# A change to a kernel

A Trainium2 kernel in Tile. Each change is traced through the code before it is run; then its result is given, and at the end why.

## The inputs

From the reference program:

~~~python
D_MODEL = 1024
BATCH = 1
SEQ = 512
DEPTH = 2
GRID_W = 64
CTX_LEN = 256
N_MIXERS = 2
NORM_EPS = 1e-6
DN_QK_HEADS = 8
DN_V_HEADS = 16
DN_HEAD_K = 128
DN_HEAD_V = 128
DN_KEY_DIM = DN_QK_HEADS * DN_HEAD_K
DN_VAL_DIM = DN_V_HEADS * DN_HEAD_V
DN_CONV_DIM = 2 * DN_KEY_DIM + DN_VAL_DIM
DN_CONV_K = 5
DN_CHUNK = 64
DN_IN_DIM = DN_CONV_DIM + DN_VAL_DIM + 4 * DN_V_HEADS
DT_MIN = 0.001
DT_MAX = 0.1
ATT_Q_HEADS = 8
ATT_KV_HEADS = 2
ATT_HEAD_DIM = 128
ATT_Q_DIM = ATT_Q_HEADS * ATT_HEAD_DIM
ATT_KV_DIM = ATT_KV_HEADS * ATT_HEAD_DIM
ATT_IN_DIM = ATT_Q_DIM + 2 * ATT_KV_DIM + ATT_Q_DIM
ATT_BLOCK = 128
ROPE_THETA = 10000.0
N_DN_LAYERS = (DEPTH + N_MIXERS - 1) // N_MIXERS
N_ATT_LAYERS = DEPTH // N_MIXERS
F32 = jnp.float32
EPS = 1e-6
MLSTM_HEADS = 8
MLSTM_DQK = 64
MLSTM_DV = 64
MLSTM_CONV = 3
MLSTM_CHUNK = 64
DIFF_HEADS = 4
DIFF_DQK = 64
DIFF_DV = 128
ROPE_BASE = 10000.0
Q_BLOCK = 128
CONV_WIDTH = 31
D_FF = 2816
N_EXPERTS = 8
TOP_K = 2
D_FF_EXPERT = 2816
def setup_inputs(seed=0):
    out = dict(first_inputs(seed))
    for name, value in second_inputs(seed + 1).items():
        if name != "x":
            out[name + "_2"] = value
    return out
def setup_inputs(seed=0):
    import zlib
    import numpy as np
    out = dict(_drawn_inputs(seed))
    spreads = {}
    factors = {'norm_g': 3.468,
     'dn_o_norm_g': 4.094,
     'att_q_norm_g': 8.0,
     'att_k_norm_g': 8.0,
     'l0_mix_pre_g_2': 2.915,
     'l0_mlstm_norm_g_2': 4.206,
     'l0_lambda_q1_2': 3.847,
     'l0_lambda_k1_2': 6.176,
     'l0_diff_norm_g_2': 3.562,
     'l1_mix_pre_g_2': 2.953,
     'l1_mix_post_g_2': 3.311,
     'l1_conv_pw1_b_2': 5.184,
     'l1_conv_dw_b_2': 2.845,
     'l1_conv_ln_b_2': 5.838,
     'l1_conv_pw2_b_2': 4.157,
     'l1_ffn_post_g_2': 4.355}
    for name, (base, spread) in spreads.items():
        noise = np.random.default_rng([zlib.crc32(name.encode()), seed]).standard_normal(out[name].shape)
        drawn = base * np.exp(spread * noise) if base else spread * noise
        out[name] = jnp.asarray(drawn.astype(out[name].dtype))
    for name, factor in factors.items():
        out[name] = (out[name] * factor).astype(out[name].dtype)
    return out
~~~

## The kernel

This version passes the check below. Parts that the changes do not touch are left out, as marked.

~~~python
import math
from contextlib import ExitStack
import numpy as np
import concourse.bass as bass
import concourse.tile as tile
from concourse import mybir
F32 = mybir.dt.float32
F32R = mybir.dt.float32r
I32 = mybir.dt.int32
AF = mybir.ActivationFunctionType
OP = mybir.AluOpType
AX = mybir.AxisListType
PSUM = bass.MemoryType.PSUM
# ... lines 14 to 22 left out
WPR, WPB, TAIL = 2, 4, 4
# ... lines 24 to 42 left out
    return max(n for (used, _), n in best.items() if used == 1024)
# ... lines 44 to 82 left out
    same = h[:, None] == h[None, :]
# ... lines 84 to 165 left out
    def tile(self, shape, dt, name):
        i = self.n[name]
        self.n[name] = i ^ 1
        return self.pools[i // 4].tile(shape, dt, name=f"bank{i}")
class Kern:
    def __init__(self, tc, I, out, cpk, vpk, cols_v):
        self.tc, self.nc, self.I, self.out = tc, tc.nc, I, out
        self.cpk, self.vpk, self.vc = cpk, vpk, cols_v
        self.ct = {}
        self.es = ExitStack()
# ... lines 176 to 193 left out
    def copy(self, eng, out, in_, scale=None):
# ... lines 195 to 209 left out
    def bcast_row(self, vec, n):
        return bass.AP(tensor=vec.tensor, offset=vec.offset, ap=[[0, 128], [1, n]])
    def setup(self):
        nc, tc, es = self.nc, self.tc, self.es
        self.cp = es.enter_context(tc.tile_pool(name="consts", bufs=1))
# ... lines 215 to 268 left out
        I = self.I
# ... lines 270 to 272 left out
        I = self.I
# ... lines 274 to 276 left out
        I = self.I
# ... lines 278 to 280 left out
    def mods_beside(self, es, bufs):
        mp = es.enter_context(self.tc.tile_pool(name="sm", bufs=1, side="right"))
# ... lines 283 to 285 left out
    def gate_tile(self, pool, key, name):
        t = pool.tile([128, 1024], F32, name=name, bufs=1)
        self.nc.sync.dma_start(t, self.bcast_row(self.gd[key], 1024))
        return t
    def norm_T(self, pool, ps, src, rs, A, Bv, hi, lo, names=("ntr", "ntr"), xn=None):
# ... lines 291 to 293 left out
        nc.scalar.activation(xn, src, AF.Copy, scale=rs)
# ... lines 295 to 313 left out
    def phase_mods0(self):
# ... lines 315 to 322 left out
        self.gd = {}
        for k in ("ada0_2_0", "ada0_2_1", "ada1_2_0", "l0_2_0", "l0_5_0", "l1_2_0", "l1_3_0", "l1_4_0", "l1_5_0"):
            self.gd[k] = self.dram.tile([1, 1024], F32, name="gd_" + k)
# ... lines 326 to 338 left out
    def phase_dn_in(self):
        nc, tc, I = self.nc, self.tc, self.I
# ... lines 341 to 357 left out
        with tc.tile_pool(name="m0", bufs=2) as mp, tc.tile_pool(name="m0p", bufs=2, space=PSUM) as mps:
            full = mp.tile([128, 8, 768], F32, name="xt_", bufs=1)
            for t in range(6):
                xt = mp.tile([128, 1024], F32, name="xt", bufs=4)
                src = I["ctx"][0, t * 128:(t + 1) * 128] if t < 2 else I["x"][0, (t - 2) * 128:(t - 1) * 128]
                nc.scalar.dma_start(xt, src)
                rs = self.tok_norm(mp, xt, "rs0")
# ... lines 365 to 371 left out
            for _ in self.mods(mp, mps, "ada0", I["ada_w"][0], (0, 1024, 512, 1536), self.v("ada_b")[:, 0:24], I["ada_b"][0], {}, 2):
# ... lines 373 to 386 left out
        with tc.tile_pool(name="inps1", bufs=1, space=PSUM) as ps1, tc.tile_pool(name="hot", bufs=1) as hp:
# ... lines 388 to 397 left out
            nc.scalar.activation(st[:, 0:512], self.sps[0], AF.Copy)
# ... lines 399 to 406 left out
    def dn_proj(self, c0, kind):
# ... lines 408 to 424 left out
        if kind == "ab":
            sb = cv.tile([128, 768], F32, name="y")
            self.mirror(sb[64:128], pb[64:128], pa[64:128], AF.Copy)
# ... lines 428 to 437 left out
        xp = self.xps[hd % 2]
        nc.scalar.activation(xp[:, 262:774], pa, AF.Copy)
        nc.scalar.activation(xp[:, 2:258], pb, AF.Copy)
        tap = self.v("dn_conv").rearrange("p (h t) -> p h t", t=5)[:, hd, :]
        acc = cv.tile([128, 772], F32, name="acc")
        nc.scalar.activation(acc, xp[:, 0:772], AF.Copy, scale=tap[:, 0:1])
        for d in range(1, 5):
            if kind == "v" and d > 4 - VP:
                term = cv.tile([128, 772], F32, name="term")
                nc.scalar.activation(term, xp[:, d:d + 772], AF.Copy, scale=tap[:, d:d + 1])
# ... lines 448 to 473 left out
    def phase_dn_gates(self):
        nc, tc, I = self.nc, self.tc, self.I
        dp = self.dnp
        t = lambda n, sh: dp.tile(sh, F32, name=n)
        with tc.tile_pool(name="gt", bufs=1) as gp, tc.tile_pool(name="gtp", bufs=1, space=PSUM) as ps:
            al = gp.tile([128, 32], F32, name="al")
            dtb = gp.tile([128, 32], F32, name="dtb")
            nc.sync.dma_start(al, self.bcast_row(I["dn_a_log"], 32))
            nc.sync.dma_start(dtb, self.bcast_row(I["dn_dt_bias"], 32))
# ... lines 483 to 518 left out
            self.egc = t("egc", [128, 2, 6, 16])
            self.kd = t("kd", [128, 2, 6, 16])
            self.gl = t("gl", [128, 2, 2, 6, 16])
            for s in range(2):
# ... lines 523 to 526 left out
                nc.scalar.activation(f(self.egc[:, s]), p1, AF.Exp)
                nc.vector.tensor_scalar(self.negegc[:, s], self.egc[:, s], -1.0, None, op0=OP.mult)
# ... lines 529 to 536 left out
    def phase_dn_T(self):
        nc, tc = self.nc, self.tc
        self.asp = self.dram.tile([2, 6, 128, 2, 16, 64], F32, name="asp")
        es = ExitStack()
        with es:
            ps = es.enter_context(tc.tile_pool(name="tps", bufs=1, space=PSUM))
            usp = self.dram.tile([2, 6, 128, 16, 64], F32, name="usp")
            v4 = lambda a: a.rearrange("p (h t) j -> p h t j", t=2)
            ea = ExitStack()
            ta = ea.enter_context(tc.tile_pool(name="ta", bufs=1))
            As = [ta.tile([96, 2, 4, 16, 16], F32, name=f"A{s}") for s in range(2)]
            with tc.tile_pool(name="tu", bufs=1) as tu, tc.tile_pool(name="t1", bufs=2) as t2:
                Us = [tu.tile([128, 96, 16], F32, name=f"U{s}") for s in range(2)]
                for m in range(6):
# ... lines 551 to 554 left out
                    for b in range(2):
# ... lines 556 to 563 left out
                        for s in range(2):
# ... lines 565 to 573 left out
                            at = t2.tile([128, 8, 64], F32, name="at")
# ... lines 575 to 579 left out
                            for hd in range(0 if (b + s) % 2 < UW else 8):
                                nc.scalar.activation(U[:, hd], D[:, hd], AF.Copy, scale=self.W[:, s, m, 8 * b + hd:8 * b + hd + 1])
# ... lines 582 to 619 left out
            ea.close()
# ... lines 621 to 623 left out
            for s in range(2):
# ... lines 625 to 627 left out
                for q in range(4):
# ... lines 629 to 632 left out
                    for e, nm in ((0, "mev"), (1, "mod")):
                        self.copy("av"[e], Zb[:, :, 16 * e + 4 * q:16 * e + 4 * q + 4], pv, scale=self.c(nm)[:, 0:1])
# ... lines 635 to 682 left out
            for _ in rest:
                pass
    def phase_dn_scan(self, O):
        nc, tc = self.nc, self.tc
        with ExitStack() as es:
            ps = es.enter_context(tc.tile_pool(name="sps", bufs=2, space=PSUM))
            pe = es.enter_context(tc.tile_pool(name="spe", bufs=1, space=PSUM))
# ... lines 690 to 693 left out
            s2 = es.enter_context(tc.tile_pool(name="s2", bufs=2))
# ... lines 695 to 697 left out
            for n, (s, m) in enumerate(steps):
# ... lines 699 to 703 left out
                if n:
                    Km = s2.tile([128, 8, 128], F32, name="Km")
                    Qm = s2.tile([128, 8, 128], F32, name="Qm")
                    nc.sync.dma_start(Km, self.ktd[m])
                    nc.sync.dma_start(Qm, self.qtd[m])
                V = s2.tile([128, 16, 128], F32, name="V")
# ... lines 710 to 714 left out
                Kt = s2.tile([128, 8, 128], F32, name="Kt")
                nc.sync.dma_start(Kt, self.ksp[m])
                for p in range(8):
                    if p == 3:
                        next(rest, None)
                    kq = ps.tile([128, 2, 2, 128], F32, name="kq") if n else None
                    for q, X in ((0, Km), (1, Qm)) if n else ():
                        for hf in range(2):
                            d = 0 if hf == s else 1
                            rows = slice(64 * hf, 64 * hf + 64)
                            nc.tensor.matmul(kq[rows, q], X[:, p, rows], S[:, d, 2 * p:2 * p + 2, :], start=True, stop=True)
                    r = s2.tile([128, 2, 128], F32, name="r") if n else None
                    vo = ps.tile([128, 4, 128], F32, name="vo")
                    vn = s2.tile([128, 2, 128], F32, name="vn")
                    vk = s2.tile([128, 2, 128], F32, name="vk")
                    kv = [pe.tile([128, 2, 128], F32, name=f"kv{hf}") for hf in range(2)]
                    for t in range(2):
                        h = 2 * p + t
                        if n:
                            nc.vector.scalar_tensor_tensor(r[:, t], kq[:, 0, t], self.negegc[:, s, m, h:h + 1], V[:, h],
                                                           op0=OP.mult, op1=OP.add)
                        nc.tensor.matmul(vo[:, t], A[:, 1, h], r[:, t] if n else V[:, h], start=True, stop=True)
                    for t in range(2 if n else 0):
                        h = 2 * p + t
# ... lines 739 to 746 stand in the diff
                    for t in range(2):
                        h = 2 * p + t
                        nc.scalar.activation(vn[:, t], vo[:, t], AF.Copy, scale=self.W[:, s, m, h:h + 1])
                    for hf in range(2):
                        rows = slice(64 * hf, 64 * hf + 64)
                        nc.tensor.matmul(kv[hf], Kt[rows, p], vk[rows], start=True, stop=True)
                    for t in range(2):
# ... lines 754 to 762 left out
                    if n:
                        nc.vector.tensor_add(O[:, m, 2 * p:2 * p + 2], O[:, m, 2 * p:2 * p + 2], vo[:, 2:4])
                    else:
                        nc.scalar.activation(O[:, m, 2 * p:2 * p + 2], vo[:, 2:4], AF.Copy)
                    next(fin, None)
                    if s == 1:
                        fin = self.dn_finish(s2, pe, O, m, p)
                        next(fin)
            for _ in rest:
                pass
            next(fin)
    def dn_finish(self, fp, ps, O, m, p):
# ... lines 775 to 779 left out
        on = fp.tile([128, 2, 128], F32, name="on")
        for t in range(2):
            nc.scalar.activation(on[:, t], O[:, m, 2 * p + t], AF.Square, accum_out=ss[:, t:t + 1])
# ... lines 783 to 787 left out
        pt = ps.tile([128, 2, 128], F32, name="ftr", bufs=1)
        for t in range(2):
            nc.scalar.activation(on[:, t], O[:, m, 2 * p + t], AF.Copy, scale=f[:, t:t + 1])
            nc.tensor.transpose(pt[:, t], on[:, t], self.ident)
        nc.vector.tensor_tensor(O[:, m, hs], pt, z, op=OP.mult)
# ... lines 793 to 797 left out
    def load_mirror(self, eng, dst, m, cs=slice(0, 1024)):
        for rows, nm, o in self.mirror_rows(m):
            src = self.I["ctx"] if nm == "ctx" else self.I["x"]
            eng.dma_start(dst[rows], src[0, o:o + 64, cs])
    def phase_dn_out(self, O, opool):
        nc, tc, I = self.nc, self.tc, self.I
# ... lines 804 to 807 left out
        W = self.W = self.e_w.enter_context(tc.tile_pool(name="aw", bufs=2, side="right"))
        with ExitStack() as es:
            og = es.enter_context(tc.tile_pool(name="og", bufs=6))
            hp = es.enter_context(tc.tile_pool(name="oh", bufs=2, side="right"))
            pa, ps = (es.enter_context(tc.tile_pool(name=n, bufs=1, space=PSUM)) for n in ("wopa", "wops"))
# ... lines 813 to 815 left out
            for nh in range(2):
                cs = slice(512 * nh, 512 * nh + 512)
                gt = hp.tile([128, 2, 512], F32, name="gt", bufs=1)
                for r in range(2):
                    nc.sync.dma_start(gt[:, r], self.bcast_row(self.gd[f"ada0_2_{r}"][:, cs], 512))
                acc = [(pa if m < 4 else ps).tile([128, 512], F32, name=f"wacc{m}") for m in range(6)]
                def operands(kt):
                    if kt % 2 == 0:
                        wh, wl, raw = (W.tile([128, 1024], t, name=n, bufs=b) for n, t, b in (("wh", F32R, AWB), ("wl", F32R, AWB), ("raw", F32, AWR)))
                        nc.sync.dma_start(raw.rearrange("p (k n) -> p k n", k=2), w[128 * kt:128 * kt + 256, cs].rearrange("(k p) n -> p k n", p=128))
                        nc.scalar.activation(wh, raw, AF.Copy, scale=g)
# ... lines 827 to 830 left out
                    self.split(oh, ol, O[:, :, kt])
# ... lines 832 to 853 left out
                if nh:
                    u = opool.tile([128, 2, 8, 768], F32R, name="O")
                for m in range(6):
# ... lines 857 to 863 left out
                    s2 = hp.tile([128, 1], F32, name="hs2")
                    nc.gpsimd.tensor_tensor(s2, ss[:, 0, m:m + 1], ss[:, 1, m:m + 1], op=OP.add)
                    rs = self.rstd(hp, s2, 1024, 1, name="rsa")
                    xn = hp.tile([128, 1024], F32, name="xn", bufs=2)
                    for c, src in ((0, h0[:, m]), (512, h1)):
                        nc.scalar.activation(xn[:, c:c + 512], src, AF.Copy, scale=rs)
# ... lines 870 to 874 left out
    def wload(self, pool, w, r0, k, c0, n, eng=None, nm="w", scale=None, bufs=None):
        nc = self.nc
        raw = pool.tile([128, k, n], F32, name=nm + "raw", bufs=bufs)
        (eng or nc.sync).dma_start(raw, w[r0:r0 + 128 * k, c0:c0 + n].rearrange("(k p) n -> p k n", p=128))
        wh = pool.tile([128, k, n], F32R, name=nm + "h")
        wl = pool.tile([128, k, n], F32R, name=nm + "l")
        self.split(wh, wl, raw)
        return wh, wl
    def phase_att(self, u, e_u):
        nc, tc, I = self.nc, self.tc, self.I
        w_in, w_out = I["att_w_in"][0], I["att_w_out"][0]
        scale = 128.0 ** -0.5
        uh, ul = u
        es = ExitStack()
        with es:
# ... lines 890 to 898 left out
            with self.e_w:
                with tc.tile_pool(name="aw2", bufs=2) as wp, tc.tile_pool(name="awp", bufs=2, space=PSUM) as ps:
                    self.consts("att", wp)
                    grow = wp.tile([128, 2, 128], F32, name="grow", bufs=1)
                    nc.sync.dma_start(grow[:, 0], self.bcast_row(I["att_q_norm_g"], 128))
                    nc.sync.dma_start(grow[:, 1], self.bcast_row(I["att_k_norm_g"], 128))
                    tabs = []
                    rc, rs_ = (self.c(n).rearrange("p (m d) -> p m d", m=4) for n in ("rc", "rs"))
                    for i in range(2):
                        C = wp.tile([128, 4, 128], F32, name=f"C{i}", bufs=1)
                        S = wp.tile([128, 4, 128], F32, name=f"S{i}", bufs=1)
# ... lines 910 to 915 left out
                    def rope(x, nh, C, S, name):
                        a = wp.tile([128, nh, 128], F32, name=name + "a")
                        b = wp.tile([128, nh, 128], F32, name=name + "b")
# ... lines 919 to 929 left out
                    for cc in (1, 0, 2, 3, 4, 5):
                        w = load((1024, 1280, 0, 256, 512, 768)[cc])
                        for m in range(6 if cc < 2 else 4):
# ... lines 933 to 939 left out
                            ss = wp.tile([128, 2], F32, name="qs")
                            qj = wp.tile([128, 2, 128], F32, name="qj")
                            for hd in range(2):
                                nc.scalar.activation(qj[:, hd], px[:, hd], AF.Square, accum_out=ss[:, hd:hd + 1])
                            rs = self.rstd(wp, ss, 128, 2, name="qrs")
                            C, S = tabs[1 if cc == 0 else 0]
                            if m2 < 2:
                                qq = wp.tile([128, 2, 128], F32, name="qra")
# ... lines 948 to 951 left out
                            if cc == 0:
                                nc.vector.tensor_tensor(qq, qq, rs[:, :, None].to_broadcast([128, 2, 128]), op=OP.mult)
                                sl = (slice(None), slice(0, 2), slice(128 * m, 128 * m + 128))
                                dh, dl = kh, kl
                            else:
                                hq = 2 * (cc - 2)
                                nc.gpsimd.tensor_scalar(rqs[:, m, hq:hq + 2], rs, scale, None, op0=OP.mult)
# ... lines 959 to 971 left out
            e_u.close()
            e_og = ExitStack()
# ... lines 974 to 978 left out
            with tc.tile_pool(name="as", bufs=2) as sp, tc.tile_pool(name="ast", bufs=2, space=PSUM, side="right") as pq, \
                    tc.tile_pool(name="asp", bufs=2, space=PSUM) as ps, ExitStack() as em:
                rest = self.mods_l1(*self.mods_beside(em, 3))
                next(rest, None)
                for hd in range(8):
# ... lines 984 to 986 left out
                    for m in range(4):
# ... lines 988 to 1003 left out
                        nc.scalar.activation(P, P, AF.Copy, scale=li)
# ... lines 1005 to 1013 left out
                    of = sp.tile([128, 512], F32, name="of")
                    nc.vector.tensor_tensor(of, po, sz[:, hd], op=OP.mult)
                    self.split(oh[:, hd], ol[:, hd], of)
                for _ in rest:
# ... lines 1018 to 1023 left out
        self.pb = [self.e_lu.enter_context(tc.tile_pool(name="pba", bufs=1, space=PSUM, side="right")),
                   self.e_pb.enter_context(tc.tile_pool(name="pbb", bufs=1, space=PSUM))]
        with tc.tile_pool(name="wpa", bufs=2, side="right") as wpa, tc.tile_pool(name="wp", bufs=WAB) as self.wp, tc.tile_pool(name="aow", bufs=2) as mp:
            gate = self.gate_tile(mp, "ada1_2_0", "gate")
# ... lines 1028 to 1030 left out
            nc.sync.dma_start(fg, self.bcast_row(I["final_norm_g"], 1024))
            AB = {r: self.AB(self.cp, "l0", 0, 1, r, self.v("l0_mix_pre_g_2")) for r in (0, 1)}
            def done(m, acc):
                if m < 4:
# ... lines 1035 to 1037 left out
                    for nh in range(2):
                        cs = slice(512 * nh, 512 * nh + 512)
                        nc.vector.tensor_tensor(t[:, cs], acc[nh], gate[:, cs], op=OP.mult)
                        (nc.gpsimd if nh == 0 else nc.vector).tensor_tensor(t[:, cs], t[:, cs], ht[:, cs], op=OP.add)
                    rs = self.tok_norm(mp, t, "frs")
                    nc.vector.scalar_tensor_tensor(x[m], t, rs, fg, op0=OP.mult, op1=OP.mult)
# ... lines 1044 to 1046 left out
            def ctx(m):
                src = mp.tile([128, 1024], F32, name="ht")
                nc.sync.dma_start(src, I["ctx_2"][0, 128 * m:128 * m + 128])
                rs = self.tok_norm(mp, src, "rsl")
                self.norm_T(mp, lambda i: self.bank(i, (128, 4, 128)), src, rs, *AB[1], *[u[:, :, 128 * m:128 * m + 128] for u in self.lu], (2 * m + 4, 2 * m + 5))
# ... lines 1052 to 1054 left out
        e_og.close()
    def tok_norm(self, pool, src, name, junk=None):
        ss = pool.tile([128, 1], F32, name=name + "s")
        if junk is None:
            junk = pool.tile([128, 1024], F32, name="xn", bufs=self.nbx)
        self.nc.scalar.activation(junk, src, AF.Square, accum_out=ss)
        return self.rstd(pool, ss, 1024, 1, name=name)
    def phase_l0_mix(self):
        nc, tc, I = self.nc, self.tc, self.I
        w = I["l0_w_in_2"]
        with ExitStack() as es:
            mv = self.mv
            es.callback(self.e_lv.close)
# ... lines 1068 to 1077 left out
            wp = self.e_lu.enter_context(tc.tile_pool(name="lw", bufs=2))
            ps = Banks(self.pb)
            self.lwt = [self.lew] * LEB + [wp] * LWB
            run = lambda c: self.l0_tok(wp, ps, c, mv, osd, qsd, ksd, vsd)
            def tok(c):
                for _ in run(c):
                    pass
            with tc.tile_pool(name="lf", bufs=2) as wf:
# ... lines 1086 to 1089 left out
                self.l0_feat(ps, wch, 128, uh, ul, lambda pa, pb: (nc.scalar.activation(gtp[96:128, 0:256], pb[96:128], AF.Copy),
                                                                 nc.scalar.activation(gtp[96:128, 256:768], pa[96:128], AF.Copy)))
# ... lines 1092 to 1094 left out
                mg = wf.tile([128, 6, 32], F32, name="mg", bufs=1)
                grow = wf.tile([128, 32], F32, name="mgb", bufs=1)
                nc.sync.dma_start(grow, self.bcast_row(I["l0_mlstm_gate_b_2"], 32))
                nc.vector.tensor_tensor(mg, gps, grow[:, None, :].to_broadcast([128, 6, 32]), op=OP.add)
                rows = self.ml_setup(lq, wf, ps, mg)
                self.consts("l0r", wp)
# ... lines 1101 to 1177 left out
            pt = ps.tile([128, 256], F32, name="pt")
# ... lines 1179 to 1221 left out
    def ml_setup(self, keep, pool, ps, mg):
# ... lines 1223 to 1232 left out
        nc.scalar.activation(e, e, AF.Exp, scale=-1.0)
# ... lines 1234 to 1305 left out
        gd = t1("mgd", [128, 2, 4, 8])
# ... lines 1307 to 1311 left out
        nc.scalar.activation(gd, gd, AF.Exp, scale=-1.0)
        return Mr, off, gd
    def l0_mlstm(self, es, hm, mqh, mql, mkh, mkl, mv, Mr, off, gd, osd):
        nc, tc = self.nc, self.tc
        if True:
            p2 = es.enter_context(tc.tile_pool(name="ml2", bufs=2, side="right"))
            ps = es.enter_context(tc.tile_pool(name="mlp", bufs=1, space=PSUM))
            self.moe_begin(p2)
            if True:
# ... lines 1321 to 1331 left out
                for h in range(8):
# ... lines 1333 to 1341 left out
                    W = [p2.tile([128, 18, 128], F32, name="mW", bufs=MWB) for d in range(2)]
# ... lines 1343 to 1378 left out
            for t in range(4):
# ... lines 1380 to 1386 left out
                rs = self.rstd(p2, ss, 64, 8, name="mrs")
                nc.vector.tensor_tensor(v, v, rs[:, :, None].to_broadcast([128, 8, 64]), op=OP.mult)
                nc.vector.tensor_mul(hm[:, t, 0:512], hm[:, t, 0:512], o)
    def l0_diff(self, es, hm, qsd, ksd, vsd):
        nc, tc, I = self.nc, self.tc, self.I
        scale = 0.125
        if True:
            p1 = es.enter_context(tc.tile_pool(name="dp1", bufs=1))
            p2 = es.enter_context(tc.tile_pool(name="dp2", bufs=2))
# ... lines 1396 to 1398 left out
            for i, n in enumerate(("q1", "k1", "q2", "k2")):
                nc.sync.dma_start(lv[:, i], self.bcast_row(I[f"l0_lambda_{n}_2"], 64))
# ... lines 1401 to 1407 left out
            for h in range(4):
# ... lines 1409 to 1417 left out
                for t in range(4):
# ... lines 1419 to 1452 left out
                    rs = self.rstd(p2, ss, 128, 1, name="drs")
                    nc.gpsimd.tensor_tensor(rs, rs, r0, op=OP.mult)
                    nc.scalar.activation(hm[:, t, 512 + 128 * h:512 + 128 * h + 128], po, AF.Copy, scale=rs)
                    yield
    def out_resid(self, wp, acc, x, g, m, t=None):
        nc = self.nc
        s2 = wp.tile([128, 2], F32, name="ors", bufs=2)
        if t is None:
            t = wp.tile([128, 1024], F32, name="xn", bufs=self.nbx)
        halves = [slice(0, 512), slice(512, 1024)]
        for nh, cs in enumerate(halves):
            nc.scalar.activation(t[:, cs], acc[nh], AF.Square, accum_out=s2[:, nh:nh + 1])
        ss = wp.tile([128, 1], F32, name="orss", bufs=2)
        nc.gpsimd.tensor_tensor(ss, s2[:, 0:1], s2[:, 1:2], op=OP.add)
        rs = self.rstd(wp, ss, 1024, 1, name="orr")
        for nh, cs in enumerate(halves):
            nc.vector.scalar_tensor_tensor(t[:, cs], acc[nh], rs, g[:, cs], op0=OP.mult, op1=OP.mult)
# ... lines 1470 to 1472 left out
    def wtile(self, src, n, scale=None, raws=None, pool=None):
        nc = self.nc
        wh = (pool or self.wp).tile([128, 1024], F32R, name="wh")
        wl = (pool or self.wp).tile([128, 1024], F32R, name="wl")
        raw = (raws or self.wp).tile([128, 1024], F32, name="raw", bufs=WAR if raws else WPR)
# ... lines 1478 to 1480 left out
        else:
            nc.scalar.activation(wh, raw, AF.Copy, scale=scale)
            nc.vector.scalar_tensor_tensor(wl, raw, scale, wh, op0=OP.mult, op1=OP.subtract)
        return [t.rearrange("p (k n) -> p k n", n=n) for t in (wh, wl)]
    def lat_step(self, mp, x, m, A, Bv, dst):
        xn = mp.tile([128, 1024], F32, name="xn", bufs=self.nbx)
        rs = self.tok_norm(mp, x, "rsn", xn)
        self.norm_T(mp, lambda i: self.bank(i, (128, 4, 128)), x, rs, A, Bv, *dst, (2 * m, 2 * m + 1), xn)
# ... lines 1489 to 1510 left out
    def l0_out(self, hm, x2):
        nc, tc, I = self.nc, self.tc, self.I
        with ExitStack() as es:
            op_ = es.enter_context(tc.tile_pool(name="lo", bufs=1))
            self.wp = es.enter_context(tc.tile_pool(name="wp", bufs=WPB))
            mp = es.enter_context(tc.tile_pool(name="ltm", bufs=2))
            hh = op_.tile([128, 8, 512], F32R, name="lhh")
            hl = op_.tile([128, 8, 512], F32R, name="lhl")
            gate = self.gate_tile(op_, "l0_2_0", "lgate")
# ... lines 1520 to 1532 left out
            def done(m, acc):
                if m < 4:
                    self.out_resid(mp, acc, x2, gate, m)
# ... lines 1536 to 1559 left out
    def phase_ffn(self, x):
        nc, tc, I = self.nc, self.tc, self.I
        w1, w3, w2 = I["l0_ffn_w1_2"], I["l0_ffn_w3_2"], I["l0_ffn_w2_2"]
        with ExitStack() as es:
            gp = es.enter_context(tc.tile_pool(name="fg", bufs=1))
            gh = gp.tile([128, 22, 512], F32R, name="gh")
            gl = gp.tile([128, 22, 512], F32R, name="gl")
            gate = self.gate_tile(gp, "l0_5_0", "fgate")
# ... lines 1568 to 1577 left out
            mp = es.enter_context(tc.tile_pool(name="ltm", bufs=2, side="right"))
            self.u = [self.up.tile([128, 8, 512], F32R, name=n) for n in ("uh", "ul")]
            A, Bv = self.AB(self.cp, "l1", 0, 1, 0, self.v("l1_mix_pre_g_2"))
            def done(m, acc):
                if m < 4:
                    self.out_resid(mp, acc, x, gate, m)
# ... lines 1584 to 1586 left out
    def phase_conv(self, x):
        nc, tc, I = self.nc, self.tc, self.I
        mo = self.mo
        mo["A"], mo["B"] = self.AB(self.cp, "l1", 3, 4, 0, self.v("l1_ffn_pre_g_2"))
        hxd = [self.dram.tile([128, 544], F32, name=f"chx{b}") for b in range(8)]
        with ExitStack() as es:
# ... lines 1593 to 1596 left out
            nc.scalar.activation(bh, row, AF.Copy)
# ... lines 1598 to 1600 left out
            op_ = es.enter_context(tc.tile_pool(name="cout", bufs=2))
            gate = self.gate_tile(op_, "l1_2_0", "cgate")
            rw = op_.tile([128, 8, 8], F32, name="rwa", bufs=1)
            nc.vector.tensor_tensor(rw, mo["rw"], mo["A"][:, :, None].to_broadcast([128, 8, 8]), op=OP.mult)
            br = wo.tile([2, 128], F32R, name="cbo", bufs=1)
            nc.scalar.activation(br, row[:, 0:128], AF.Copy, scale=0.0, bias=1.0)
            with tc.tile_pool(name="cc", bufs=1) as cp:
# ... lines 1608 to 1615 left out
                def taps(b, hf):
# ... lines 1617 to 1620 left out
                    x4 = cp.tile([128, 4, n, w], F32, name="cx4", bufs=2)
                    for j in range(4):
                        for i in range(n):
                            o = 1 + j + (384 * i if hf else 128)
                            nc.sync.dma_start(x4[32 * j:32 * j + 32, :, i], hxd[b][:, o:o + w].rearrange("(q c) t -> c q t", q=4))
                    p = self.bank(4 + (b + hf) % 2, (128, 256))
                    for g in range(8):
                        r = 128 if g < 7 else 96
                        for q in range(4):
                            nc.tensor.matmul(p[32 * q:32 * q + 32], wt[0:r, q, g], x4[0:r, q, :, 4 * g:4 * g + w - 28], start=g == 0, stop=g == 7)
# ... lines 1631 to 1635 left out
                def slow(b, h):
                    tap = self.v("l1_dwc").rearrange("p (b t) -> p b t", t=31)[:, b]
                    acc = cp.tile([128, 512], F32, name="cacc", bufs=1)
                    nc.scalar.activation(acc, h[:, 1:513], AF.Copy, scale=tap[:, 0:1])
# ... lines 1640 to 1649 left out
                def means(n):
                    for b, hf in [lag.pop(0) for _ in range(n)]:
# ... lines 1652 to 1685 left out
                def norm(hf):
# ... lines 1687 to 1690 left out
                    nc.scalar.activation(row, mu[hf][0][0:1, 0:256], AF.Copy)
# ... lines 1692 to 1697 left out
                    rs = self.bank((7, 3)[hf])
                    var = rs[:, 0:2]
# ... lines 1700 to 1710 left out
                    for m in range(2):
                        nc.tensor.matmul(rs[:, 256 + 128 * m:384 + 128 * m], one, dg[m], start=True, stop=True)
                    rstd = rs[:, None, 256:512]
# ... lines 1714 to 1756 left out
                for m in (2, 3):
                    self.out_resid(op_, res[m][1], x, gate, m, ts[:, m - 2])
            ol = es.enter_context(tc.tile_pool(name="coul", bufs=2))
            rows = [self.gate_tile(ol, f"l1_{i}_0", f"mrow{i}") for i in (4, 3)]
            rs4 = op_.tile([128, 4], F32, name="rs4", bufs=1)
            lg = None
            for m in (2, 3, 0, 1):
# ... lines 1764 to 1770 stand in the diff
                    for k in range(4):
                        q = 4 * b + k
                        nc.tensor.transpose(pt[:, k], x[:, m, 128 * q:128 * q + 128], self.ident)
                    self.copy("va"[b], xt[:, 4 * b:4 * b + 4], pt)
                if lg is None:
                    lg = self.bank(b0, (128, 5, 8))
                    for k in range(8):
                        nc.tensor.matmul(lg[:, 4], mo["B"][:, k:k + 1].to_broadcast([128, 128]), mo["rw"][:, k], start=k == 0, stop=k == 7)
                for k in range(8):
                    nc.tensor.matmul(lg[:, m], xt[:, k], rw[:, k], start=k == 0, stop=k == 7)
                un = ol.tile([128, 1024], F32, name="un")
                rs = self.tok_norm(ol, x[:, m], "rsm", un)
                nc.gpsimd.tensor_copy(rs4[:, m:m + 1], rs)
                nc.vector.scalar_tensor_tensor(un, x[:, m], rs, rows[0], op0=OP.mult, op1=OP.mult)
# ... lines 1785 to 1787 left out
                nc.sync.dma_start(mo["u"][128 * m:128 * m + 128], un)
            c0 = ol.tile([128, 8], F32, name="lg0", bufs=1)
            nc.vector.tensor_copy(c0, lg[:, 4])
            for m in range(4):
                nc.vector.scalar_tensor_tensor(mo["L"][:, m], lg[:, m], rs4[:, m:m + 1], c0, op0=OP.mult, op1=OP.add)
    def wload2(self, pool, src, n, split=True):
        nc = self.nc
        raw = pool.tile([128, 2048], F32, name="mraw", bufs=self.nraw)
        ld = nc.sync.dma_start(raw.rearrange("p (k n) -> p k n", n=n), src)
        self.nload += 1
        if self.nload == 3:
            self.tc.add_manual_dep(ld.ins, self.gathered, mybir.DependencyInfo(
# ... lines 1800 to 1806 stand in the diff
                    mybir.DependencyClass.NoSync, mybir.DependencyReason.DATA), reason="the first expert's slots come first")
        return [t.rearrange("p (k n) -> p k n", n=n) for t in w]
    def moe_begin(self, pool):
        nc, tc, I = self.nc, self.tc, self.I
# ... lines 1811 to 1817 stand in the diff
        nc.sync.dma_start(mo["rw"], I["l1_router_w_2"].rearrange("(k p) e -> p k e", p=128))
        self.consts("moe", cp)
        z = pool.tile([128, 512], F32, name="mee", bufs=3)
        nc.gpsimd.memset(z, 0.0)
        for b in range(5):
            for nh in range(2):
                nc.scalar.dma_start(mo["y"][128 * b:128 * b + 128, 512 * nh:512 * nh + 512], z)
    def moe_route(self, rp, xp, ps, tabd):
        nc, tc = self.nc, self.tc
        mo = self.mo
# ... lines 1828 to 1831 left out
        L = mo["L"]
# ... lines 1833 to 1861 left out
        pt = ps.tile([128, 4, 8], F32, name="magB")
# ... lines 1863 to 1888 left out
        V.tensor_copy(mo["ids"][:, 0:8], tabf)
# ... lines 1890 to 1901 left out
        ohs = [xp.tile([128, 4, 256], F32, name="mxi") for _ in range(2)]
# ... lines 1903 to 1912 left out
        mo["slots"] = V.tensor_copy(ff, ft[:, :, 0:3]).ins.name
        tb = mo["first"]
# ... lines 1915 to 1947 left out
        slot = rp.tile([128, 2, 4], I32, name="slot", bufs=1)
        V.tensor_copy(slot, sf)
        st = []
        for m in range(4):
            for i in range(2):
                st.append(nc.gpsimd.indirect_dma_start(
                    out=tabd, out_offset=bass.IndirectOffsetOnAxis(ap=slot[:, i, m:m + 1], axis=0),
# ... lines 1955 to 1970 left out
        V.tensor_copy(mo["ids"][:, 8:16], tabf)
        yield
    def moe_in(self, xp, ps, pt, src, blocks, src_table=True):
# ... lines 1974 to 1983 left out
        for n, rows in blocks:
# ... lines 1985 to 1990 left out
            xi = xp.tile([128, 1024], F32, name="mxi")
# ... lines 1992 to 2007 left out
    def moe_put(self, dst, blk, y):
        n, si, _ = blk
        self.nc.gpsimd.indirect_dma_start(out=dst, out_offset=bass.IndirectOffsetOnAxis(ap=si, axis=0),
                                          in_=y[:n], in_offset=None, compute_op=OP.add)
    def moe_ws(self, pools, W, hl, dst, acc_h):
        nc = self.nc
        xp, wp, yp, ps, pt = pools
        hi, lo, _, blocks = hl
        acc = [[yp.tile([128, 512], F32, name=f"my{2 * b + nh}") for nh in range(2)] for b in range(2)]
        def flush(c, gh, gl):
            _, wh, wl = self.wload2(wp, W[2][256 * c:256 * c + 256].rearrange("(k p) n -> p k n", p=128), 1024)
# ... lines 2019 to 2026 left out
        for c in range(11):
            w1, w3 = (self.wload2(wp, W[i][:, 256 * c:256 * c + 256].rearrange("(k p) n -> p k n", p=128), 256) for i in (0, 1))
# ... lines 2029 to 2045 left out
        for b in range(2):
            y = xp.tile([128, 1024], F32, name="mxi")
# ... lines 2048 to 2050 left out
    def moe_ts(self, pools, W, hl, dst, acc_h):
        nc = self.nc
        xp, wp, yp, ps, pt = pools
# ... lines 2054 to 2065 left out
        def flush(c, nk, gh, gl, gf):
            for s in range(nk // 2):
                o = 512 * c + 256 * s
                w = self.wload2(wp, W[2][o:o + 256].rearrange("(k p) n -> p k n", p=128), 1024, full)
# ... lines 2070 to 2080 left out
        for c in range(6):
# ... lines 2082 to 2089 left out
            for k0 in range(0, 8, ks):
                w1, w3 = (self.wload2(wp, W[i][128 * k0:128 * (k0 + ks), 512 * c:512 * c + n].rearrange("(k p) n -> p k n", p=128), n, full)
# ... lines 2092 to 2126 left out
        if full:
            y = xp.tile([128, 1024], F32, name="mxi")
            for nh in range(2):
                self.copy("av"[nh], y[:, 512 * nh:512 * nh + 512], acc[nh], scale=blocks[0][2])
            self.moe_put(dst, blocks[0], y)
        if r:
            y = xp.tile([128, 1024], F32, name="mxi")
            g = blocks[-1][2]
            n = 1024 // parts
            self.copy("a", y[0:r, 0:n], ach[0:r, 0:n], scale=g)
            for q in range(1, parts):
# ... lines 2138 to 2150 stand in the diff
            sp = (mybir.EngineType.SP,)
            why = "an expert's number, from a comparison of ranks"
            def weights(col):
                eid = nc.values_load(col, engines=sp, min_val=0, max_val=7, skip_runtime_bounds_check_because=why)
                return [self.I[f"l1_moe_w{i}_2"][bass.ds(eid, 1)].rearrange("o a n -> (o a) n") for i in (1, 3, 2)]
            def rows(r):
                return [(min(128, CAPS[r] - o), tabd[BASES[r] + o:min(BASES[r] + o + 128, BASES[r + 1])]) for o in range(0, CAPS[r], 128)]
            feed = lambda j: [self.moe_in(xp, ps, pt, ud, rows(r)) for r in TURNS[j]] if j < len(TURNS) else None
            with tc.tile_pool(name="rt", bufs=1) as rp:
                route = self.moe_route(rp, xp, ps, tabd)
# ... lines 2161 to 2166 stand in the diff
                while going:
                    for i, g in enumerate(list(going)):
                        at = next(g, None)
                        if at is None:
                            going.remove(g)
                        elif at and g is going[-1]:
                            hl = feed(j + 1)
            nov = nc.values_load(tab[0:1, 15:16], min_val=0, max_val=NOV,
                                 skip_runtime_bounds_check_because="the counts sum to 1024, and none is above 512")
            with tc.For_i(0, nov, 1) as it:
# ... lines 2177 to 2192 stand in the diff
        tc = self.tc
        self.setup()
        self.dram = self.es.enter_context(tc.tile_pool(name="dram", bufs=1, space=bass.MemoryType.DRAM))
        self.phase_mods0()
        e_o, e_x, self.e_w = ExitStack(), ExitStack(), ExitStack()
        self.e_lv, self.e_pb = ExitStack(), ExitStack()
        self.e_lu, self.e_hm = ExitStack(), ExitStack()
        right = lambda e, n: e.enter_context(tc.tile_pool(name=n, bufs=1, side="right"))
        with tc.tile_pool(name="dnp", bufs=1) as self.dnp:
            self.consts("dn", self.dnp)
            with ExitStack() as self.e_in:
# ... lines 2204 to 2207 left out
            O = opool.tile([128, 6, 16, 128], F32, name="O")
            self.phase_dn_scan(O)
        u = self.phase_dn_out(O, opool)
        self.phase_att(u, e_o)
        self.nbx = 2
        hm = self.phase_l0_mix()
        x = right(e_x, "xp").tile([128, 4, 1024], F32, name="x")
        self.nc.sync.dma_start(x, self.xsp.rearrange("m p d -> p m d"))
        with tc.tile_pool(name="up", bufs=1, side="right") as self.up, tc.tile_pool(name="pb", bufs=1, space=PSUM) as pb:
            self.pb = [pb, pb]
            self.l0_out(hm, x)
            self.e_hm.close()
# ... lines 2220 to 2226 stand in the diff
    "dn_o_norm_g", "dn_w_out", "att_w_in", "att_q_norm_g", "att_k_norm_g", "att_w_out", "final_norm_g", "c_2",
    "ctx_2", "c_ctx_2", "l0_mod_w_2", "l0_mod_b_2", "l0_mix_pre_g_2", "l0_mix_post_g_2", "l0_w_in_2",
    "l0_mlstm_gate_b_2", "l0_mlstm_conv_w_2", "l0_mlstm_norm_g_2", "l0_lambda_q1_2", "l0_lambda_k1_2",
    "l0_lambda_q2_2", "l0_lambda_k2_2", "l0_diff_norm_g_2", "l0_w_out_2", "l0_ffn_pre_g_2",
    "l0_ffn_post_g_2", "l0_ffn_w1_2", "l0_ffn_w3_2", "l0_ffn_w2_2", "l1_mod_w_2", "l1_mod_b_2",
    "l1_mix_pre_g_2", "l1_mix_post_g_2", "l1_conv_pw1_w_2", "l1_conv_pw1_b_2", "l1_conv_dw_w_2",
    "l1_conv_dw_b_2", "l1_conv_ln_g_2", "l1_conv_ln_b_2", "l1_conv_pw2_w_2", "l1_conv_pw2_b_2",
# ... lines 2234 to 2251 left out
    I = {n: given(n, a) for n, a in inputs.items() if n not in PACKED or n in ROWS}
# ... lines 2253 to 2259 left out
~~~

## The check

Each version is built for the chip and then run in the instruction-level simulator with its race detector on. The run must end, and the outputs must be finite and agree with the reference within bounds. A version can fail by a data race, a semaphore race, a deadlock, NaN or inf, wrong values, a read of memory that it has not written, or a refusal by the build. The simulator fills memory that was never written with NaN and refuses most reads of bytes that still belong to an earlier tile. Tile gives a tile its slot at its first write; tiles of one tag take their slots in the order in which the code first writes them, while other ready work may be reordered; a deadlock over slots is found when the kernel is built.

## Change 1, to the kernel above

~~~diff
--- before.py
+++ after.py
@@ -739,8 +739,10 @@
                         if s == 0:
                             nc.scalar.activation(O[:, m, h], kq[:, 1, t], AF.Copy, scale=self.egc[:, s, m, h:h + 1])
                         else:
-                            nc.vector.scalar_tensor_tensor(O[:, m, h], kq[:, 1, t], self.egc[:, s, m, h:h + 1], O[:, m, h],
-                                                           op0=OP.mult, op1=OP.add)
+                            oq = s2.tile([128, 2, 128], F32, name="oq") if t == 0 else oq
+                            nc.scalar.activation(oq[:, t], kq[:, 1, t], AF.Copy, scale=self.egc[:, s, m, h:h + 1])
+                            if t:
+                                nc.gpsimd.tensor_add(O[:, m, 2 * p:2 * p + 2], O[:, m, 2 * p:2 * p + 2], oq)
                     for t in range(2):
                         h = 2 * p + t
                         nc.scalar.activation(vk[:, t], vo[:, t], AF.Copy, scale=self.kd[:, s, m, h:h + 1])
@@ -1764,7 +1766,6 @@
                 b0, acc = res[m] if m > 1 else pw2(m)
                 if m < 2:
                     self.out_resid(ol, acc, x, gate, m)
-                nc.sync.dma_start(mo["x"][:, m], x[:, m])
                 xt = ol.tile([128, 8, 128], F32, name="xfull")
                 for b in range(2):
                     pt = self.bank(b0 + b, (128, 4, 128))
@@ -1800,7 +1801,7 @@
                 mybir.DependencyClass.Sync, mybir.DependencyReason.DATA), reason="the first expert's tokens come first")
         w = [raw]
         if split:
-            w += [pool.tile([128, 2048], F32R, name=nm, bufs=4) for nm in ("mwh", "mwl")]
+            w += [pool.tile([128, 2048], F32R, name=nm, bufs=3) for nm in ("mwh", "mwl")]
             lo = self.split(w[1], w[2], raw)
             if self.nload <= 2:
                 self.tc.add_manual_dep(lo.ins, self.mo["slots"], mybir.DependencyInfo(
@@ -1811,7 +1812,7 @@
         dt = lambda sh, n, d=F32: self.dram.tile(sh, d, name=n)
         cp = self.cp
         self.mo = mo = {"u": dt([512, 1024], "mu_"), "tab": dt([BASES[8] + 128 * NOV, 3], "mtab", I32),
-                        "y": dt([640, 1024], "mya"), "x": dt([128, 4, 1024], "mx4"),
+                        "y": dt([640, 1024], "mya"),
                         "first": cp.tile([128, 2, 3], I32, name="mo_f"), "ids": cp.tile([128, 16], I32, name="mo_t"),
                         "L": cp.tile([128, 4, 8], F32, name="mo_L"), "rw": cp.tile([128, 8, 8], F32, name="mo_rw")}
         nc.scalar.dma_start(mo["tab"], self.cpk["slots"])
@@ -2138,13 +2139,12 @@
                 self.copy("v", y[0:r, n * q:n * q + n], ach[r * q:r * q + r, 0:n])
             self.copy("a", y[0:r, n:], y[0:r, n:], scale=g)
             self.moe_put(dst, blocks[-1], y)
-    def phase_moe(self, e_x):
+    def phase_moe(self, x):
         nc, tc, mo = self.nc, self.tc, self.mo
-        ud, tabd, ya, x4, tab = (mo[n] for n in ("u", "tab", "y", "x", "ids"))
-        e_x.close()
+        ud, tabd, ya, tab = (mo[n] for n in ("u", "tab", "y", "ids"))
         with tc.tile_pool(name="mxp", bufs=2) as xp, tc.tile_pool(name="mwp", bufs=2) as wp, \
                 tc.tile_pool(name="myp", bufs=1, space=PSUM) as yp, tc.tile_pool(name="mps", bufs=1, space=PSUM) as ps, \
-                tc.tile_pool(name="mpt", bufs=1, space=PSUM) as pt:
+                tc.tile_pool(name="mpt", bufs=1, space=PSUM) as pt, ExitStack() as es:
             self.nraw = 8
             self.nload, self.gathered = 0, None
             pools = (xp, wp, yp, ps, pt)
@@ -2161,6 +2161,7 @@
                 next(route)
                 hl = [self.moe_in(xp, ps, pt, ud, [(128, mo["first"][:, b]) for b in range(2)], False)]
                 next(route)
+            gate = self.gate_tile(es.enter_context(tc.tile_pool(name="mg", bufs=1)), "l1_5_0", "mgate")
             for j, turn in enumerate(TURNS):
                 run = self.moe_ws if CAPS[turn[0]] == 256 else self.moe_ts
                 going = [run(pools, weights(tab[0:1, r:r + 1]), hl[i], ya, ("my2", "my3")[i]) for i, r in enumerate(turn)]
@@ -2177,16 +2178,12 @@
                 hl = self.moe_in(xp, ps, pt, ud, [(128, tabd[bass.ds(BASES[8] + it * 128, 128)])])
                 for _ in self.moe_ts(pools, weights(tab[0:1, bass.ds(it + 8, 1)]), hl, ya, "my2"):
                     pass
-        with tc.tile_pool(name="me", bufs=2) as ep:
-            gate = self.gate_tile(ep, "l1_5_0", "mgate")
             for m in range(4):
-                y = ep.tile([128, 1024], F32, name="ye", bufs=4)
-                xt = ep.tile([128, 1024], F32, name="xe", bufs=4)
-                nc.sync.dma_start(xt, x4[:, m])
+                y = wp.tile([128, 2048], F32, name="mraw", bufs=self.nraw)[:, 0:1024]
                 nc.sync.dma_start(y, ya[128 * m:128 * m + 128])
-                rs = self.tok_norm(ep, y, "rse")
+                rs = self.tok_norm(xp, y, "rse", xp.tile([128, 1024], F32, name="mxi"))
                 nc.vector.scalar_tensor_tensor(y, y, rs, gate, op0=OP.mult, op1=OP.mult)
-                nc.vector.tensor_add(y, y, xt)
+                nc.vector.tensor_add(y, y, x[:, m])
                 for rows, o in ((slice(0, 64), 64 * m), (slice(64, 128), 64 * (7 - m))):
                     nc.scalar.dma_start(self.out[0, o:o + 64], y[rows])
     def run(self):
@@ -2220,7 +2217,8 @@
             with tc.tile_pool(name="wp", bufs=WPB) as self.wp:
                 self.phase_ffn(x)
                 self.phase_conv(x)
-        self.phase_moe(e_x)
+        self.phase_moe(x)
+        e_x.close()
         self.es.close()
 INPUTS = [
     "x", "c", "ctx", "c_ctx", "norm_g", "ada_w", "ada_b", "dn_w_in", "dn_conv_w", "dn_a_log", "dn_dt_bias",
~~~

### Trace

1. The diff, hunk by hunk.
- Scan, `s == 1` branch: a VectorE fused multiply-add from PSUM becomes two ScalarE scaled copies into a new tile `oq` (pool `s2`, 2 slots of 1 KiB) and one GpSimd add over both heads of `O`.
- `phase_conv`: the store of `x[:, m]` to `mo["x"]` goes.
- `wload2`: tags `mwh` and `mwl` go from 4 slots to 3.
- `moe_begin`: the DRAM tile `mx4` goes.
- `phase_moe`: it takes `x` instead of `e_x`, and no longer closes `e_x`; an ExitStack `es` joins the `with`.
- Pool `mg` opens after `rt` and holds the gate.
- Final loop: pool `me` goes; `y` takes a `mraw` slot, the junk a `mxi` slot, the statistics go in `mxp`, and `x[:, m]` is read from SBUF.
- `run`: passes `x`, and closes `e_x` afterwards.

2. Is `oq` always bound? The loop is `for t in range(2 if n else 0)`. At t=0 the conditional expression makes the tile; at t=1 it keeps that same object. With n=0 the body does not run. The next p makes a new tile at t=0. For p=0: `oq[:, 0]` and `oq[:, 1]` are written by ScalarE, then under `if t:` the add reads both halves. No half is read unwritten.

3. Is the add legal and equal? Operands are `O[:, m, 2*p:2*p+2]`, shape [128,2,128], and `oq`, [128,2,128], both fp32 SBUF. The Trainium skill's PSUM page forbids GpSimd any PSUM operand; here only ScalarE reads `kq[:, 1, t]`, and the add takes only `O` and `oq`, so the rule is kept. The value is egc·kq + O for h=2p and 2p+1, the old result up to rounding of one product. `egc` columns have the same index as before.

4. Who orders these accesses? `kq[:, 1, t]` is now read by ScalarE while VectorE reads `kq[:, 0, t]` from the same 2 KiB bank (2·2·128·4 = 2048 bytes). That would be a collision if unordered; Tile serialises same-bank pairs of two engines, and the `s == 0` branch already makes this very pairing. The later `nc.vector.tensor_add(O..., O..., vo[:, 2:4])` overlaps the GpSimd output and follows it by tracked RAW and WAW dependencies. `dn_finish` reads `O` after both. When p=7 ends, the finisher of that p also follows the vector add. No hole.

5. Slots of `oq`: first writes in order p=0, 1, 2. At p=2 the p=0 slot is awaited; its last reader is p=0's GpSimd add, which needs only `O` and `oq`. Nothing there depends on a later `oq`, so no cycle. Space grows by 2 KiB in `s2`; the total cannot be formed, since other tiles are left out.

6. Does `x` still hold what `mx4` held? In `phase_conv` the store stood after `out_resid` for m<2, and for m=2, 3 after the earlier `out_resid(op_, res[m][1], x, gate, m, ts...)`. The printed lines after it only read `x[:, m]`: transposes, `tok_norm(ol, x[:, m], "rsm", un)` whose output is `un`, and the scaled product into `un`. So x[:, m] after the loop equals the old DRAM copy. Lines 1785 to 1787 are left out; the diff does not touch them.

7. Is `x`'s memory still its own? `x` comes from `right(e_x, "xp").tile(...)`. The pools `up`, `pb` and `wp` opened after it close at the end of their `with`, before `self.phase_moe(x)`. `e_x.close()` now follows phase_moe, so the pool lives across the last read `nc.vector.tensor_add(y, y, x[:, m])`. The local `xp` in phase_moe is the `mxp` pool, a different object; `x` is not reassigned in the printed body. `mo["x"]` and `x4` have no printed use left.

8. Space in the MoE. Kept: `x`, 4·1024·4 = 16384 bytes per partition. Freed: one slot of 2048·4 = 8192 in each of `mwh` and `mwl`, 16384 bytes together. During `rt` the balance is therefore zero, apart from a few [128,1]-class statistics tags in `mxp`. After `rt` closes, the gate adds 4096 bytes, at least partly in room that `rt` gave back; the size of `rt` is left out, though it holds the routing work. No refusal can be derived from this, but it is a residual risk.

9. Can three slots deadlock? In `moe_ws`, one chunk makes w1 and w3 (slots 0, 1), and a flush makes one more (slot 2). The next w1 needs slot 0, whose readers are the previous chunk's products, and these do not need the next weights. In a turn of two `moe_ts` generators: suppose g0 loads w1, w3 into slots 0, 1 and yields, then g1's w1 takes slot 2 and g1's w3 needs slot 0. Its release needs g0's matmuls, and those need g0's two tiles, already written. Would they need anything of g1? The printed loops keep each generator's operands its own, and ready work may pass. A flush loads its own `w` and multiplies at once from it. `gh`, `gl` handling is in left-out lines, but they come to `flush` as arguments, before it loads its weights. A hold of four split tiles at once would close a cycle, but a printed call unpacks `w1, w3` or one `w`. No cycle found.

10. The manual edges: loads 1 and 2 have splits after `slots`, load 3 waits on `gathered`. Three slots suffice for loads 1 to 3, and neither edge's source needs weights. These remain acyclic.

11. The gate: `gate_tile` issues a sync DMA into `mg`, whose memory may have been `rt`'s. Tile makes it wait for those releases. Routing work was issued by `next(route)` before; it depends on no expert weight load. `self.gd["l1_5_0"]` is in the list of DRAM tiles and the `dram` pool is still open. Pool order: `es` is the last context manager, so `mg` closes before `mpt` to `mxp`. Right nesting.

12. Final loop, m=0: it is level with `with tc.For_i`, so outside the dynamic loop. `y` is a [128,2048] tile cut to 1024 columns; the DMA writes those 1024 and every later read takes only those. Four `y` tiles meet eight slots, so reuse is only of older weights. The junk `mxi` is 4 KiB like its tag; m=2 awaits m=0's Square, harmless. The read of `ya` follows the accumulating `moe_put` by tracked dependencies on the same DRAM tile, as it did from the old pool.

13. m=3: `tensor_add(y, y, x[:, 3])` has both inputs starting at partition 0, so the Vector quadrant hang named by the Trainium skill's Vector page does not arise. Output rows 192..255 and 64·4 = 256..319 are as before. `rs` is [128,1] fp32 and `gate` [128,1024], legal for that instruction.

14. Weighing: no certain fault appears. Riskiest access is the late read of `x[:, m]`, closed by `e_x.close()` standing after `self.phase_moe(x)`. Remaining doubts are the SBUF total in the scan and MoE, and slot pressure with three weight buffers. The forecast is a pass.

Verdict before the run: it passes the check (chance of passing: 83 in 100).

### Result

The version passed the check.

## Why change 1 passed

A near version deadlocked:

~~~text
DeadlockException: Deadlock detected!
Tile mraw_33368 (needed by I-33327, BassTileLoopBlock from kernel.py::2184) is waiting for a slot of tag 'mraw' (without tag= or offset=, a tile's tag is its name) of pool 'mwp' (bufs=8); only 3 of that tag's slots are held (by mraw_33314, mraw_33316, mraw_33317), but this control-flow block can't start until as many are free as its body uses.
If the tiles on a line above must be live at the same time, raise bufs= for their tag or give some of them another tag.
  line 2262, in kernel: with tile.TileContext(nc, schedule_with_timeline_sim=True) as tc:
~~~

From that version to this one (the hunks that bear on the fault; 3 others are left out):

~~~diff
--- before.py
+++ after.py
@@ -2141,11 +2140,10 @@
             self.copy("a", y[0:r, n:], y[0:r, n:], scale=g)
             self.moe_put(dst, blocks[-1], y)
-    def phase_moe(self, e_x):
+    def phase_moe(self, x):
         nc, tc, mo = self.nc, self.tc, self.mo
-        ud, tabd, ya, x4, tab = (mo[n] for n in ("u", "tab", "y", "x", "ids"))
-        e_x.close()
+        ud, tabd, ya, tab = (mo[n] for n in ("u", "tab", "y", "ids"))
         with tc.tile_pool(name="mxp", bufs=2) as xp, tc.tile_pool(name="mwp", bufs=2) as wp, \
                 tc.tile_pool(name="myp", bufs=1, space=PSUM) as yp, tc.tile_pool(name="mps", bufs=1, space=PSUM) as ps, \
-                tc.tile_pool(name="mpt", bufs=1, space=PSUM) as pt:
+                tc.tile_pool(name="mpt", bufs=1, space=PSUM) as pt, ExitStack() as es:
             self.nraw = 8
             self.nload, self.gathered = 0, None
@@ -2164,4 +2162,5 @@
                 hl = [self.moe_in(xp, ps, pt, ud, [(128, mo["first"][:, b]) for b in range(2)], False)]
                 next(route)
+            gate = self.gate_tile(es.enter_context(tc.tile_pool(name="mg", bufs=1)), "l1_5_0", "mgate")
             for j, turn in enumerate(TURNS):
                 run = self.moe_ws if CAPS[turn[0]] == 256 else self.moe_ts
@@ -2174,10 +2173,4 @@
                         elif at and g is going[-1]:
                             hl = feed(j + 1)
-            big = lambda: wp.tile([128, 2048], F32, name="mraw", bufs=self.nraw).rearrange("p (k n) -> p k n", n=1024)
-            gate = big()[:, 0]
-            nc.sync.dma_start(gate, self.bcast_row(self.gd["l1_5_0"], 1024))
-            xt = [big() for _ in range(2)]
-            for i in range(2):
-                nc.sync.dma_start(xt[i], x4[:, 2 * i:2 * i + 2])
             nov = nc.values_load(tab[0:1, 15:16], min_val=0, max_val=NOV,
                                  skip_runtime_bounds_check_because="the counts sum to 1024, and none is above 512")
@@ -2187,11 +2180,9 @@
                     pass
             for m in range(4):
-                if m % 2 == 0:
-                    yt = big()
-                y = yt[:, m % 2]
+                y = wp.tile([128, 2048], F32, name="mraw", bufs=self.nraw)[:, 0:1024]
                 nc.sync.dma_start(y, ya[128 * m:128 * m + 128])
                 rs = self.tok_norm(xp, y, "rse", xp.tile([128, 1024], F32, name="mxi"))
                 nc.vector.scalar_tensor_tensor(y, y, rs, gate, op0=OP.mult, op1=OP.mult)
-                nc.vector.tensor_add(y, y, xt[m // 2][:, m % 2])
+                nc.vector.tensor_add(y, y, x[:, m])
                 for rows, o in ((slice(0, 64), 64 * m), (slice(64, 128), 64 * (7 - m))):
                     nc.scalar.dma_start(self.out[0, o:o + 64], y[rows])
@@ -2227,5 +2218,6 @@
                 self.phase_ffn(x)
                 self.phase_conv(x)
-        self.phase_moe(e_x)
+        self.phase_moe(x)
+        e_x.close()
         self.es.close()
 INPUTS = [
~~~

The easiest place to break is SBUF held across `with tc.For_i(0, nov, 1) as it:`. The message gives the rule: a control-flow block "can't start until as many are free as its body uses". The loop body runs `moe_ts`, whose `wload2` calls take `mraw` tiles.

The near version wrote three `mraw` tiles before the loop: `gate = big()[:, 0]` and `xt = [big() for _ in range(2)]`. Their readers stand after the loop, so none could be released first. That matches the message: 3 of 8 slots held, so 5 free. The body's need is not printed; it must exceed 5. Pairing the three named ids with gate and the two `xt` tiles is likely, since the message prints ids only.

This version holds no `mraw` tile across the block by its printed lines. The gate sits in its own pool (`name="mg"`), the residual is read straight from `x[:, m]`, and `y = wp.tile([128, 2048], F32, name="mraw", ...)` is first written after the loop. `x` stays owned because `e_x.close()` follows `self.phase_moe(x)`. The kernel before the change was protected by opening pool `me` only after the MoE pools closed. The deadlock arose while building, so no program existed.

The trace in hindsight. Step 12 came nearest the deciding fact: the final loop, with its `y` tiles, stands outside the dynamic loop. It did not ask what the block needs free, and step 14 named the lifetime of `x` as riskiest, so the block's slot demand was left unclosed.

Recounted: `x` is 4·1024·4 = 16384 bytes per partition, and one slot each of `mwh` and `mwl` frees 2·8192 = 16384.

Step 8 rested on the unseen size of `rt`; steps 9 and 10 rested on left-out `moe_ws` and `moe_ts` lines and on where `gathered` is set. The pass settles the build's space and the three-slot door; it settles nothing about a chip.

To carry over. When tiles are held across a Tile control-flow block for use after it, count per tag the slots still held at its start: as the message puts it, the block "can't start until as many are free as its body uses". Prefer a separate pool, or a first write after the block.
